# A change to a kernel

A Trainium2 kernel in raw Bass. Each change is traced through the code before it is run; then its result is given, and at the end why.

## The inputs

From the reference program:

~~~python
D_MODEL = 1024
BATCH = 1
SEQ = 512
DEPTH = 2
EPS = 1e-6
ROPE_THETA = 10000.0
NEG = -1e30
TINY = 1e-30
Q_BLOCK = 128
NSA_HEADS = 8
NSA_KV_GROUPS = 2
NSA_HEAD_DIM = 64
CMP_BLOCK = 32
CMP_STRIDE = 16
CMP_HIDDEN = 4 * NSA_HEAD_DIM
SLC_BLOCK = 64
SLC_TOPK = 16
N_LOCAL_FORCED = 2
FORCE_BONUS = 1e4
SLC_Q_BLOCK = 64
WINDOW = 512
MLA_HEADS = 8
MLA_Q_LORA = 256
MLA_KV_LORA = 128
MLA_NOPE = 64
MLA_ROPE = 32
MLA_V = 64
D_FF = 4 * D_MODEL
NSA_Q_COLS = NSA_HEADS * NSA_HEAD_DIM
NSA_KV_COLS = 2 * NSA_KV_GROUPS * NSA_HEAD_DIM
NSA_GATE_COLS = 3 * NSA_HEADS
IN_SPLITS = (NSA_Q_COLS, NSA_KV_COLS, NSA_KV_COLS, NSA_KV_COLS, NSA_GATE_COLS,
             MLA_Q_LORA, MLA_KV_LORA, MLA_ROPE, D_MODEL, D_MODEL)
IN_COLS = sum(IN_SPLITS)
kernel_name = 'hybrid_nsa_mla_gated_block'
_gather_bg = jax.vmap(jax.vmap(lambda t, i: t[i]))
_drawn_inputs = setup_inputs
def setup_inputs(seed: int = 0) -> dict:
    key = jax.random.key(seed)
    ks = jax.random.split(key, 20)
    L = DEPTH
    hd = NSA_HEAD_DIM
    def nrm(k, shape, scale):
        return jax.random.normal(k, shape, jnp.float32) * scale
    def gain(k, shape):
        return 1.0 + nrm(k, shape, 0.02)
    return {
        'x': nrm(ks[0], (BATCH, SEQ, D_MODEL), 1.0),
        'attn_norm': gain(ks[1], (L, D_MODEL)),
        'w_in': nrm(ks[2], (L, D_MODEL, IN_COLS), D_MODEL ** -0.5),
        'cmp_pe': nrm(ks[3], (L, 2, CMP_BLOCK, hd), 0.1),
        'cmp_w1': nrm(ks[4], (L, 2, CMP_BLOCK * hd, CMP_HIDDEN), (CMP_BLOCK * hd) ** -0.5),
        'cmp_w2': nrm(ks[5], (L, 2, CMP_HIDDEN, hd), CMP_HIDDEN ** -0.5),
        'nsa_w_o': nrm(ks[6], (L, NSA_Q_COLS, D_MODEL), NSA_Q_COLS ** -0.5),
        'mla_q_norm': gain(ks[7], (L, MLA_Q_LORA)),
        'mla_kv_norm': gain(ks[8], (L, MLA_KV_LORA)),
        'mla_w_uq': nrm(ks[9], (L, MLA_Q_LORA, MLA_HEADS * (MLA_NOPE + MLA_ROPE)), MLA_Q_LORA ** -0.5),
        'mla_w_ukv': nrm(ks[10], (L, MLA_KV_LORA, MLA_HEADS * (MLA_NOPE + MLA_V)), MLA_KV_LORA ** -0.5),
        'mla_w_o': nrm(ks[11], (L, MLA_HEADS * MLA_V, D_MODEL), (MLA_HEADS * MLA_V) ** -0.5),
        'w_out': nrm(ks[12], (L, D_MODEL, D_MODEL), D_MODEL ** -0.5),
        'mlp_norm': gain(ks[13], (L, D_MODEL)),
        'w_up': nrm(ks[14], (L, D_MODEL, D_FF), D_MODEL ** -0.5),
        'w_down': nrm(ks[15], (L, D_FF, D_MODEL), D_FF ** -0.5),
        'final_norm': gain(ks[16], (D_MODEL,)),
    }
def setup_inputs(seed=0):
    import zlib
    import numpy as np
    out = dict(_drawn_inputs(seed))
    spreads = {}
    factors = {'attn_norm': 8.0,
     'cmp_pe': 2.711,
     'mla_q_norm': 8.0,
     'mla_kv_norm': 8.0,
     'final_norm': 2.846}
    for name, (base, spread) in spreads.items():
        noise = np.random.default_rng([zlib.crc32(name.encode()), seed]).standard_normal(out[name].shape)
        drawn = base * np.exp(spread * noise) if base else spread * noise
        out[name] = jnp.asarray(drawn.astype(out[name].dtype))
    for name, factor in factors.items():
        out[name] = (out[name] * factor).astype(out[name].dtype)
    return out
~~~

## The kernel

This version passes the check below. Parts that the changes do not touch are left out, as marked.

~~~python
from contextlib import ExitStack
import concourse.bass as bass
from concourse import mybir
F32 = mybir.dt.float32
R32 = mybir.dt.float32r
BF16 = mybir.dt.bfloat16
ACT = mybir.ActivationFunctionType
ALU = mybir.AluOpType
AX = mybir.AxisListType
P = 128
L = 2
S = 512
D = 1024
KT = D // P
QT = S // P
HD = 64
# ... lines 17 to 19 left out
NC = 32
# ... lines 21 to 32 left out
UNIT = {item: u for u, item in enumerate(UNITS)}
U_WB = len(UNITS)
U_OUT = U_WB + KT // 2
U_MLP = U_OUT + KT
QUARTERS = 4
U_QUARTER = 2 * KT
NU = U_MLP + QUARTERS * U_QUARTER
SMALL_UNITS = ("W1", "W2K", "W2V")
SMALL = [u for u, item in enumerate(UNITS) if item[0] in SMALL_UNITS]
BIG = [u for u in range(NU) if u not in SMALL]
SN = {u: n for n, u in enumerate(SMALL)}
BN = {u: b for b, u in enumerate(BIG)}
NS, NB = len(SMALL), len(BIG)
# ... lines 46 to 52 left out
WUSED0 = 2
# ... lines 54 to 66 left out
PIECES = 4
FIRST_STEPS = [0, 0, 1, 1, 2, 3, 4, 5, 6, 7, 8, 9]
# ... lines 69 to 71 left out
for n in range(len(DURING) * PIECES):
    at = FIRST_STEPS[n] if n < 3 * PIECES else 11 + (n - 3 * PIECES) * 4 // 3
# ... lines 74 to 103 left out
G_OUT = len(TILES)
G_MLP = G_OUT + KT
NG = G_MLP + QUARTERS * U_QUARTER
GFREE0 = KT + 4
# ... lines 108 to 127 left out
for i in range(STEPS):
# ... lines 129 to 134 left out
        if KEY_STEP[p, e] == i - 1:
            MLO["PE", p, e] = len(MLO)
    for t in EMPTY_AT[i - 2]:
        if t[0] == "MQ":
# ... lines 139 to 144 stand in the diff
    def restart(self):
        self.eng.sem_clear(self.sem)
        self.n = 0
    def mark(self, ins):
        ins.then_inc(self.sem, 1)
        self.n += 1
    def wait(self):
        self.eng.wait_ge(self.sem, self.n)
def build(nc, units, units_n, params, x_in, tables, cf32, cmasks, gates_dram, out):
    ctx = ExitStack()
    with ctx:
        def sb(name, shape, dt):
            return ctx.enter_context(nc.sbuf_tensor(name, shape, dt))
        def bank(name):
            return ctx.enter_context(nc.psum_tensor(name, [P, 512], F32))
        def sem(name):
            return ctx.enter_context(nc.semaphore(name))
        x = sb("x", [P, KT, S], F32)
# ... lines 163 to 168 stand in the diff
            pass
        pcT = sb("pcT", [P, 2, 2, S], R32)
        with nc.sbuf_tensor("narrow", [P, 2, 2, 1024], R32) as narrow:
            with nc.sbuf_tensor("stage_n", [P, 2, 1024], F32) as stage_n:
                pass
        cn = sb("cn", [P, 2, 3, S], R32)
        on = sb("on", [P, 2, 3, S], R32)
        vblk = sb("vblk", [P, 2, 4, P], R32)
        F = sb("F", [P, 8, S], F32)
        E = sb("E", [P, 6, S], F32)
        Y = sb("Y", [P, 2, S], F32)
        rs = sb("rs", [P, S], F32)
        kpe = sb("kpe", [P, S], F32)
        rope = sb("rope", [P, 3, S], F32)
        constf = sb("constf", [P, 2, P], F32)
        constb = sb("constb", [P, 3, P], BF16)
        ones = sb("ones", [P, P], F32)
# ... lines 186 to 188 left out
        rc = sb("rc", [P, 2, QT], F32)
# ... lines 190 to 197 left out
        VN = area[:, 8192:10240].rearrange("p (t b g n) -> p t b g n", t=QT, b=2, g=2)
        MQ = area[:, 0:4096].rearrange("p (s e c n) -> p s e c n", s=2, e=2, c=2)
        MK = area[:, 4096:8192].rearrange("p (s e c n) -> p s e c n", s=2, e=2, c=2)
        MV = [pcT[:, 0, :, :].rearrange("p c n -> p (c n)").rearrange("p (t e n) -> p t e n", t=QT, e=2),
              area[:, 8192:9216].rearrange("p (t e n) -> p t e n", t=QT, e=2)]
        H = area[:, 0:8192].rearrange("p (c m n) -> p c m n", c=2, m=KT)
# ... lines 204 to 206 left out
        kcmp = area_b[:, S + PT_STEP:S + PT_STEP + 4 * NC].rearrange("p (c n) -> p c n", c=2)
        HV = area_b[:, 4352:5376].rearrange("p (c j g n) -> p c j g n", c=2, j=2, g=2)
        ident, mask01 = constf[:, 0, :], constf[:, 1, :].rearrange("p (q n) -> p q n", q=QT)
        identb, causal = constb[:, 0, :], constb[:, 1, :]
# ... lines 211 to 221 stand in the diff
        hid_a, hid_b = F[0:64, 6, 0:256], F[0:64, 6, 256:512]
# ... lines 223 to 230 stand in the diff
        def staged(u):
            return stage_n[:, SN[u] % 2, :] if u in SN else stage[:, BN[u] % 2, :]
        def split_begins(eng, l, u, f=0):
            if u in SN:
                eng.wait_ge(s_wn[SN[u] % 2], l * (8 * NS) + (SN[u] // 2 + 1) * 16)
# ... lines 236 to 241 stand in the diff
            else:
                eng.wait_ge(s_whi, l * NB + f * U_QUARTER + (BN[u] + 1))
        def split_done(eng, l, u, f=0):
            if u in SN:
                eng.wait_ge(s_wlon[SN[u] % 2], l * (NS // 2) + (SN[u] // 2 + 1))
            else:
                eng.wait_ge(s_wlo[BN[u] % 2], l * (NB // 2) + f * KT + (BN[u] // 2 + 1))
        def g_tile(t):
            return PS[BANK[t]]
        def last_tile(n):
            return PS[LAST_BANKS[n % 4]]
        def b_tile(m):
            return (SB + TP)[m % 4]
# ... lines 255 to 280 left out
        s_wfirst, s_hifirst, s_lofirst = sems("s_wfirst", "s_hifirst", "s_lofirst")
        s_w = sems("s_w0", "s_w1")
        s_wn = sems("s_wn0", "s_wn1")
        s_whi, s_whin = sems("s_whi", "s_whin")
        s_wlon = sems("s_wlon0", "s_wlon1")
        s_wlo = sems("s_wlo0", "s_wlo1")
        s_wused = sem("s_wused")
        s_first = sem("s_first")
        s_gfree = sem("s_gfree")
# ... lines 290 to 293 left out
        s_ms, s_rms, s_rec, s_diag, s_spread, s_rs = sems("s_ms", "s_rms", "s_rec", "s_diag", "s_spread", "s_rs")
# ... lines 295 to 297 left out
        s_rhi, s_rlo, s_kl = sems("s_rhi", "s_rlo", "s_kl")
        s_vhi, s_vlo = sems("s_vhi", "s_vlo")
        s_cc, s_tb, s_tbhi, s_tblo = sems("s_cc", "s_tb", "s_tbhi", "s_tblo")
        s_tgT, s_tg, s_gt = sems("s_tgT", "s_tg", "s_gt")
        s_pe1, s_swap, s_kpe = sems("s_pe1", "s_swap", "s_kpe")
        s_csq, s_cms, s_crms, s_cdiag, s_cspread = sems("s_csq", "s_cms", "s_crms", "s_cdiag", "s_cspread")
        s_csum = sem("s_csum")
        s_cf, s_chi, s_clo = sems("s_cf", "s_chi", "s_clo")
        s_ty = sem("s_ty")
        s_gst = sems("s_gst0", "s_gst1")
        s_ald = sems("s_ald0", "s_ald1")
        s_gld = sems("s_gld0", "s_gld1", "s_gld2", "s_gld3", "s_gld4", "s_gld5")
        s_hcp, s_hsum, s_ht, s_hs = sems("s_hcp", "s_hsum", "s_ht", "s_hs")
        s_hT, s_hThi = sems("s_hT", "s_hThi")
        s_kchi = sem("s_kchi")
        s_cs, s_cmax, s_cexp, s_cw = sems("s_cs", "s_cmax", "s_cexp", "s_cw")
        s_cT, s_cThi = sems("s_cT", "s_cThi")
        s_scores, s_max, s_exp, s_rsum, s_scl = sems("s_scores", "s_max", "s_exp", "s_rsum", "s_scl")
        s_trans, s_phi, s_plo = sems("s_trans", "s_phi", "s_plo")
        s_pv = sem("s_pv")
# ... lines 318 to 324 stand in the diff
        s_carry = sem("s_carry")
        s_dvec = sem("s_dvec")
        block = ctx.enter_context(nc.Block())
        @block.sync
        def _(sp):
            def load(n, eng_slot):
                sp.dma_start(stage[:, eng_slot, :], units[bass.ds(n, 1)].rearrange("o p n -> (o p) n")).then_inc(s_w[eng_slot], 16)
# ... lines 332 to 334 left out
            sp.dma_start(stage[:, 0, 0:512], units[0][:, 0:512]).then_inc(s_wfirst, 16)
            sp.dma_start(stage[:, 0, 512:1024], units[0][:, 512:1024]).then_inc(s_w[0], 16)
            for i in range(1, 4):
                sp.dma_start(x[:, 2 * i:2 * i + 2, :], x_in[:, 2 * i:2 * i + 2, :]).then_inc(s_x[i + 1], 16)
            sp.dma_start(stage[:, 1, :], units[1]).then_inc(s_w[1], 16)
            for l in range(L):
                for u in range(U_MLP):
                    if u == U_OUT:
                        sp.wait_ge(s_wused, l * NU + (U_OUT + WUSED0))
# ... lines 344 to 368 left out
        def _(pool):
# ... lines 370 to 376 left out
            for l in range(L):
                def key_rest(br):
                    pool.wait_ge(s_rhi, l * 6 + (br + 1))
                    for gr in range(2):
                        src = F[64 * gr:64 * gr + 64, 4 + (br + 1) % 2, :]
# ... lines 382 to 385 left out
                def scale(j):
# ... lines 387 to 392 left out
                def split_lo(u):
                    split_rounded(pool, l, u)
                    pool.tensor_tensor(wslot(u)[:, 1, :], staged(u), wslot(u)[:, 0, :], ALU.subtract)\
                        .then_inc(s_wlo[BN[u] % 2], 1)
# ... lines 397 to 474 left out
                            mla_query_rest(t[1], t[2])
                    for m in LATE_AT.get(i, []):
                        load_late_gate(m)
                for u in range(U_WB + 2, U_OUT + 1):
# ... lines 479 to 491 stand in the diff
                    .then_inc(s_xs, 1)
            for b in range(1, KT, 2):
                pool.wait_ge(s_find, b // 2 + 1)
                pool.dma_start(out[b], final[b]).then_inc(s_outp, 16)
        @block.scalar
        def _(act):
            def split_hi(l, u, f=0):
                split_begins(act, l, u, f)
                act.activation(wslot(u)[:, 0, :], staged(u), ACT.Copy).then_inc(s_whin if u in SN else s_whi, 1)
            def row_square(n, m):
                if m >= 3:
                    act.wait_ge(s_sqadd, n * KT + (m - 1))
                act.activation(F[:, m % 2 if m > 0 else 2, :], x[:, m, :], ACT.Square).then_inc(s_sq, 1)
            def row_hi(m, gain):
                act.activation(xg[:, 0, m, :], x[:, m, :], ACT.Copy, scale=gain).then_inc(s_xhi, 1)
            def square(n, m, x_ready, gain):
# ... lines 508 to 516 stand in the diff
            for i in range(2):
                act.dma_start(x[:, i, :], x_in[:, i, :]).then_inc(s_x[i], 16)
            act.wait_ge(s_eps, 1)
            act.activation(nmx[:, 0:1], eps, ACT.Sqrt)
            act.wait_ge(s_params, 16)
            for m in range(KT):
                act.wait_ge(s_x[m if m < 2 else m // 2 + 1], 16)
                row_hi(m, par_all[:, PR_ATTN + m:PR_ATTN + m + 1])
                if m == 0:
                    act.wait_ge(s_wfirst, 16)
                    act.activation(wslot(0)[:, 0, 0:512], staged(0)[:, 0:512], ACT.Copy).then_inc(s_hifirst, 1)
                if m == 1:
                    act.wait_ge(s_w[0], 16)
                    act.activation(wslot(0)[:, 0, 512:1024], staged(0)[:, 512:1024], ACT.Copy).then_inc(s_whi, 1)
# ... lines 531 to 535 left out
            for l in range(L):
# ... lines 537 to 558 left out
                def v_hi():
                    act.wait_ge(s_rs, l * 2 + 1)
                    act.wait_ge(s_wused, l * NU + (UNIT["V", 1] + 1 + WUSED0))
                    for tt in range(QT):
                        src = SB[tt // 2][:, 256 * (tt % 2):256 * (tt % 2) + 256].rearrange("p (a n) -> p a n", n=HD)
                        dst = VN[:, tt, :, :, 0:HD].rearrange("p b g n -> p (b g) n")
                        ins = act.activation(dst, src, ACT.Copy, scale=rc[:, 0, tt:tt + 1])
                    ins.then_inc(s_vhi, 1)
                def copies(kind):
                    if kind == 0:
                        act.wait_ge(s_roped, l * 7 + 1)
                        src = F[:, 4, :]
                    else:
                        emptied(("VC", 0))
                        act.wait_ge(s_tb, l * 2 + 1)
                        src = E[:, 0, :]
# ... lines 575 to 593 left out
                def c_root():
                    act.wait_ge(s_cms, l + 1)
                    for kind in range(2):
                        ins = act.activation(crc[:, 1, kind, :], g_tile(("CM", 0))[:, QT * kind:QT * kind + QT], ACT.Sqrt,
                                             scale=1.0 / (128 if kind else 256), bias=eps)
# ... lines 599 to 608 left out
                def hidden_hi(kind):
# ... lines 610 to 614 left out
                    else:
                        dst = HV[:, 0, :, :, :].rearrange("p j g (r n) -> p (j g) r n", n=NC)
                        src = hT.rearrange("p (a n) -> p a n", n=NC).unsqueeze(2).broadcast_to([P, 4, 4, NC])
# ... lines 618 to 621 left out
                def vc_hi():
                    act.wait_ge(s_wused, l * NU + (UNIT["W2V", 0] + 1 + WUSED0))
                    for b in range(4):
                        rows = slice(32 * b, 32 * b + 32)
                        src = g_tile(("W2V", 0))[rows, 0:2 * HD].rearrange("p (g n) -> p g n", g=2)
# ... lines 627 to 670 left out
                def mla_v(p):
                    act.wait_ge(s_pv, l * NHP + V_AFTER[p])
                    act.wait_ge(s_wused, l * NU + (UNIT["MLA", p] + 1 + WUSED0))
                    src = g_tile(("MV", p, 0))[:, :].rearrange("p (a n) -> p a n", n=HD)
# ... lines 675 to 779 left out
                for m in range(KT):
                    if m % 2 == 0:
                        split_hi(l, U_WB + m // 2 + 2)
                    act.wait_ge(s_mg, l * KT + (m + 1))
                    act.activation(H[:, 0, m, :], F[:, 6 + m % 2, :], ACT.Copy).then_inc(s_mghi, 1)
# ... lines 785 to 814 stand in the diff
                act.activation(final[b], turned[b][:, :], ACT.Copy, scale=rc[:, 0, b % QT:b % QT + 1]).then_inc(s_fina, 1)
        @block.vector
        def _(dve):
            chain = Chain(dve, s_dvec)
            def split_lo(l, u, f=0):
                split_rounded(dve, l, u, f)
                dve.tensor_tensor(wslot(u)[:, 1, :], staged(u), wslot(u)[:, 0, :], ALU.subtract)\
                    .then_inc(s_wlon[SN[u] % 2] if u in SN else s_wlo[BN[u] % 2], 1)
            def rest(out_ap, full, scale, hi):
                return dve.scalar_tensor_tensor(out_ap, full, scale, hi, ALU.mult, ALU.subtract)
            def row_sum(n, m):
                dve.wait_ge(s_sq, n * KT + (m + 1))
                if m > 0:
                    if m > 1:
                        dve.wait_ge(s_sqadd, n * KT + m)
                    dve.tensor_tensor(F[:, 2, :], F[:, 2, :], F[:, m % 2, :], ALU.add).then_inc(s_sqadd, 2 if m == 1 else 1)
            def masks():
                dve.wait_ge(s_const, 48)
                dve.tensor_copy(constb[:, :, :].rearrange("p c n -> p (c n)"), F[:, 4, 0:3 * P]).then_inc(s_masks, 1)
# ... lines 834 to 839 left out
            def first_lo(u):
                return dve.tensor_tensor(wslot(u)[:, 1, 0:512], staged(u)[:, 0:512], wslot(u)[:, 0, 0:512], ALU.subtract)
            def second_lo(u):
                return dve.tensor_tensor(wslot(u)[:, 1, 512:1024], staged(u)[:, 512:1024], wslot(u)[:, 0, 512:1024],
                                         ALU.subtract)
# ... lines 845 to 867 left out
            for l in range(L):
# ... lines 869 to 895 left out
                def v_lo():
                    dve.wait_ge(s_vhi, l + 1)
                    for tt in range(QT):
                        src = SB[tt // 2][:, 256 * (tt % 2):256 * (tt % 2) + 256].rearrange("p (a n) -> p a n", n=HD)
# ... lines 900 to 1201 left out
                for m in range(KT):
# ... lines 1203 to 1215 left out
                    dve.tensor_tensor(F[:, 6 + m % 2, :], F[:, 4 + m % 2, :], half_out[m], ALU.add).then_inc(s_mg, 1)
                merged_lo(KT - 1)
                for m in range(KT):
                    dve.wait_ge(s_wused, l * NU + (U_OUT + m + 1 + WUSED0))
                    dve.scalar_tensor_tensor(x[:, m, :], last_tile(m)[:, :], 0.5, x[:, m, :], ALU.mult, ALU.add)\
                        .then_inc(s_gfree, 1)
                    split_lo(l, U_OUT + m + 2)
                    norm_sum(l * 2 + 1, m, par[:, PR_MLP + m:PR_MLP + m + 1])
                def up(f):
                    for m in range(KT):
                        if isinstance(f, int) and m == 0:
                            norm_diagonals(l * 2 + 1)
# ... lines 1228 to 1261 stand in the diff
            dve.reciprocal(rc[:, 0, :], rc[:, 1, :]).then_inc(s_rec, 1)
            dve.wait_ge(s_rec, L * 2 + 1)
            for b in range(1, KT, 2):
                dve.wait_ge(s_turned, b + 1)
                dve.tensor_scalar(final[b], turned[b][:, :], rc[:, 0, b % QT:b % QT + 1], None, ALU.mult).then_inc(s_find, 1)
        @block.tensor
        def _(pe):
            def three(dst, a, b, first, last):
                pe.matmul(dst, a(0), b(0), start=first, stop=False)
                pe.matmul(dst, a(0), b(1), start=False, stop=False)
                return pe.matmul(dst, a(1), b(0), start=False, stop=last)
            def wtile(u, k, width=P):
                return lambda c: wslot(u)[:, c, k * width:(k + 1) * width]
            def rows(t, k):
                return lambda c: t[:, c, k, :]
            def tile(dst, u, t, first=None):
                for k in range(KT):
                    if first is not None:
                        first(k)
                    ins = three(dst, wtile(u, k), rows(t, k), k == 0, k == KT - 1)
                ins.then_inc(s_wused, 1)
# ... lines 1283 to 1291 left out
            for l in range(L):
# ... lines 1293 to 1302 left out
                def values_of(hf):
                    u = UNIT["V", hf]
                    unit(u)
                    for tt in range(QT):
                        dst = SB[tt // 2][:, 256 * (tt % 2):256 * (tt % 2) + 256]
                        for k in range(4):
                            a, b = rows(xg, 4 * hf + k), wtile(u, k, 256)
                            cols = slice(tt * P, (tt + 1) * P)
                            pe.matmul(dst, a(0)[:, cols], b(0), start=hf == 0 and k == 0 and tt % 2 == 0, stop=False,
                                      skip_group_check=True)
                            pe.matmul(dst, a(0)[:, cols], b(1), start=False, stop=False, skip_group_check=True)
                            ins = pe.matmul(dst, a(1)[:, cols], b(0), start=False, stop=hf == 1 and k == 3,
                                            skip_group_check=True)
# ... lines 1316 to 1360 left out
                def compressed_scores(i, piece):
                    dst, q2 = g_tile(("CS", i)), piece // 4
# ... lines 1363 to 1477 left out
                def products(i):
                    t, e, br, qt = JOBS[i]
                    w = (qt + 1) * P
                    dst = score_tile(i)
# ... lines 1482 to 1508 left out
                def values(j):
# ... lines 1510 to 1512 left out
                    dst = O[n % 2]
                    opens = kt == QT - 1 and br == 0
# ... lines 1515 to 1521 left out
                    if nsa and br == 1 and kt == 0:
                        gr, b = t // 2, 2 * (t % 2) + e
                        emptied(("WT", gr))
                        for c in range(2):
                            pe.matmul(dst[:, :], vblk[:, gr, b, :], pcT[:, gr, c, :], start=False, stop=False,
                                      skip_group_check=True)
                    v = VN[:, kt, br, t // 2, :] if nsa else MV[t % 2][:, kt, e, :]
                    for c in range(2):
                        ins = pe.matmul(dst[:, kt * P:S], v, PT[:, slot, c, kt * S:(kt + 1) * S - kt * P],
                                        start=opens and c == 0, stop=closes(j) is not None and c == 1,
                                        skip_group_check=True)
# ... lines 1533 to 1546 left out
                def between(item, piece):
                    name, i = item
                    if name == "GATE":
                        gate(i, piece)
                    elif name == "MLA":
                        mla(i, piece)
                    elif name == "WA":
                        nsa_half(i, piece)
                    else:
                        weights_T(i)
# ... lines 1557 to 1601 left out
                def out_ready(m):
                    unit(U_OUT + m)
                    pe.wait_ge(s_gfree, l * NG + (BEFORE[G_OUT + m] + 1 + GFREE0))
# ... lines 1605 to 1613 left out
                def up(f):
                    for m in range(KT):
                        u = U_MLP + m
                        split_done(pe, l, u, f)
                        pe.wait_ge(s_gfree, l * NG + f * U_QUARTER + (G_MLP + m + 1 + GFREE0 - 4))
                        before = None
                        if isinstance(f, int) and m == 0:
                            before = lambda k: pe.wait_ge(s_xlo, l * 16 + (8 + k + 1))
                        if isinstance(f, int) and m == 1:
                            before = lambda k: spread(l * 2 + 1) if k == 5 else None
# ... lines 1624 to 1636 stand in the diff
                    up(f + 1)
                down(QUARTERS - 1)
            def turn_x(b, ms):
                for m in ms:
                    if b % QT == 0:
                        pe.wait_ge(s_xs, m + 1)
                    ins = pe.transpose(turned[b][:, (m % QT) * P:(m % QT) * P + P],
                                       xs[m][:, (b % QT) * P:(b % QT) * P + P], ident)
# ... lines 1645 to 1651 stand in the diff
            pe.wait_ge(s_sqadd, L * 2 * KT + KT - 1)
            last_squares(F[:, 2, :], True)
            turn_x(0, range(4)).then_inc(s_turned, 1)
            pe.wait_ge(s_sq, L * 2 * KT + KT)
            last_squares(F[:, 1, :], False).then_inc(s_ms, 1)
# ... lines 1657 to 1662 left out
            pe.wait_ge(s_gfree, L * NG + GFREE0)
            turn_x(6, range(4, 8)).then_inc(s_turned, 1)
            pe.wait_ge(s_rms, L * 2 + 1)
            turn_x(7, range(4, 8)).then_inc(s_turned, 1)
def _columns(w, cols):
    import numpy as np
    w = w[:, cols]
    return np.ascontiguousarray(w.reshape(-1, P, w.shape[1]).transpose(1, 0, 2)).reshape(P, -1)
def _units(w):
# ... lines 1672 to 1675 left out
    for l in range(L):
        wi, w1, w2 = w["w_in"][l], w["cmp_w1"][l], w["cmp_w2"][l]
        def put(u, slab):
            dst = narrow[l * NS + SN[u]] if u in SN else slabs[l * NB + BN[u]]
            dst[:, :slab.shape[1]] = slab
# ... lines 1681 to 1699 left out
        put(UNIT["W2K", 0], _columns(w2[0], np.concatenate([r(64), r(64)])))
        put(UNIT["W2V", 0], _columns(w2[1], r(64)))
        for p in range(PAIRS):
            head = np.concatenate([r(96), r(80, 96), r(64, 80)])
            uq = _columns(w["mla_w_uq"][l], np.concatenate([192 * p + head, 192 * p + 96 + head]))
            kv = [256 * p + 128 * e + o + r(64) for o in (0, 64) for e in range(2)]
            put(UNIT["MLA", p], np.concatenate([uq, _columns(w["mla_w_ukv"][l], np.concatenate(kv))], axis=1))
        for i in range(KT // 2):
            for u, name in ((UNIT["WA", i], "nsa_w_o"), (U_WB + i, "mla_w_o")):
                put(u, np.concatenate([_columns(w[name][l], r(128 * m, 128 * m + 128)) for m in (2 * i, 2 * i + 1)], axis=1))
        for m in range(KT):
            c = r(128 * m, 128 * m + 128)
# ... lines 1712 to 1718 stand in the diff
    cols = []
    for l in range(L):
        for name in ("attn_norm", "mlp_norm", "mla_q_norm", "mla_kv_norm"):
            cols.append(w[name][l].reshape(-1, P).T)
# ... lines 1723 to 1725 left out
    return np.ascontiguousarray(np.concatenate(cols, axis=1))
def _constants():
    import numpy as np
    def angles(d):
        inv = np.float32(10000.0) ** (-np.arange(0, d, 2, dtype=np.float32) / np.float32(d))
# ... lines 1731 to 1757 left out
    ins = {k: nc.dram_tensor(k, v.shape, mb.dt.from_np(v.dtype), kind="ExternalInput").ap() for k, v in arrays.items()}
# ... lines 1759 to 1764 left out
~~~

## The check

Each version is built for the chip and then run in the instruction-level simulator with its race detector on. The run must end, and the outputs must be finite and agree with the reference within bounds. A version can fail by a data race, a semaphore race, a deadlock, NaN or inf, wrong values, a read of memory that it has not written, or a refusal by the build. The simulator fills memory that was never written with NaN and refuses most reads of bytes that still belong to an earlier tile.

## Change 1, to the kernel above

~~~diff
--- before.py
+++ after.py
@@ -139,6 +139,12 @@
             MLO[t] = len(MLO)
 NMHI, NMLO = len(MHI), len(MLO)
 AREA = 10240
+SUPERS = KT // 2
+HALF = S // 2
+A11, A12, A22, S1, S2, S3, S4 = range(7)
+B11, B22, B21, T1, T2, T3, T4 = range(7)
+PRODUCTS = [(A11, B11, 2, 0), (S2, T2, 2, 1), (S1, T1, 1, 0), (S3, T3, 3, 0), (A12, B21, 0, 1), (S4, B22, 0, 0),
+            (A22, T4, 1, 1)]
 class Chain:
     def __init__(self, eng, sem):
         self.eng, self.sem, self.n = eng, sem, 0
@@ -163,6 +169,11 @@
         stage = sb("stage", [P, 2, 1024], F32)
         wsplit = sb("wsplit", [P, 2, 2, 1024], R32)
         xg = sb("xg", [P, 2, KT, S], R32)
+        with nc.sbuf_tensor("halves", [P, 2, SUPERS, 7, HALF], R32) as halves:
+            with nc.sbuf_tensor("dsplit", [P, 2, 2, 7, 2, P], R32) as dsplit:
+                with nc.sbuf_tensor("wsum", [P, 4, 2 * P], F32) as wsum0:
+                    with nc.sbuf_tensor("upair", [P, 2, HALF], F32) as upair:
+                        pass
         area = sb("area", [P, AREA], R32)
         area_b = sb("area_b", [P, 2 * 2 * PT_LEN], R32)
         with nc.sbuf_tensor("csq", [P, 3, S], F32) as csq:
@@ -211,11 +222,15 @@
         cmask = constb[:, 2, :].rearrange("p (q n) -> p q n", q=QT)
         cosN, sinN, tabM = rope[:, 0, :], rope[:, 1, :], rope[:, 2, :]
         cosR, sinR = Y[:, 0, :], Y[:, 1, :]
+        wsum = [wsum0[:, :, :], E[:, 4:6, :].rearrange("p a (b n) -> p (a b) n", b=2)]
+        mixed = [F[:, 4:8, :].rearrange("p a (b n) -> p (a b) n", b=2), E[:, 0:4, :].rearrange("p a (b n) -> p (a b) n", b=2)]
+        U2, U3, U4, U1 = upair[:, 0, :], upair[:, 1, :], kpe[:, 0:HALF], kpe[:, HALF:S]
         G = [bank("G0"), bank("G1")]
         SB = [bank("S0"), bank("S1")]
         TP = [bank("T0"), bank("T1")]
         O = [bank("O0"), bank("O1")]
         PS = G + TP + O
+        SETS = [[G[0], G[1], O[0], O[1]], [SB[0], SB[1], TP[0], TP[1]]]
         def sems(*names):
             return [sem(n) for n in names]
         eps = small[:, 0, 16:17]
@@ -223,8 +238,8 @@
         maskrow = F[:, 7, :]
         tbf = E[:, 3:5, :].rearrange("p a n -> p (a n)")
         half_out = [E[:, 4, :], E[:, 5, :], Y[:, 0, :], Y[:, 1, :], rs[:, :], kpe[:, :], E[:, 0, :], E[:, 1, :]]
-        xs = [E[:, 0, :], E[:, 1, :], E[:, 2, :], E[:, 3, :], E[:, 4, :], E[:, 5, :], rs[:, :], kpe[:, :]]
-        turned = SB[0:1] + TP + G + O + SB[1:2]
+        xs = [E[:, 0, :], E[:, 1, :], E[:, 2, :], E[:, 3, :], rope[:, 0, :], rope[:, 1, :], rs[:, :], rope[:, 2, :]]
+        turned = G + O[0:1] + TP + SB + O[1:2]
         final = [F[:, 4, :], F[:, 5, :], F[:, 6, :], F[:, 7, :], F[:, 0, :], F[:, 1, :], Y[:, 0, :], Y[:, 1, :]]
         def wslot(u):
             return narrow[:, SN[u] % 2] if u in SN else wsplit[:, BN[u] % 2]
@@ -236,6 +251,11 @@
             else:
                 eng.wait_ge(s_w[BN[u] % 2], l * (8 * NB) + f * (16 * KT) + (BN[u] // 2 + 1) * 16)
             eng.wait_ge(s_wused, l * NU + f * U_QUARTER + (earlier(u) + 1 + WUSED0))
+        def down_landed(eng, l, k, f):
+            b = BN[U_MLP + KT + k]
+            eng.wait_ge(s_w[b % 2], l * (8 * NB) + f * (16 * KT) + (b // 2 + 1) * 16)
+        def down_slot(k):
+            return BN[U_MLP + KT + k] % 2
         def split_rounded(eng, l, u, f=0):
             if u in SN:
                 eng.wait_ge(s_whin, l * NS + (SN[u] + 1))
@@ -318,7 +338,9 @@
         s_ohi, s_ofree, s_olo = sems("s_ohi", "s_ofree", "s_olo")
         s_mready, s_mhi, s_mlo = sems("s_mready", "s_mhi", "s_mlo")
         s_mab, s_mg, s_mghi, s_mglo = sems("s_mab", "s_mg", "s_mghi", "s_mglo")
-        s_hsq, s_hhi, s_hlo = sems("s_hsq", "s_hhi", "s_hlo")
+        s_hsq, s_hmix, s_hpart, s_hhi, s_hlo = sems("s_hsq", "s_hmix", "s_hpart", "s_hhi", "s_hlo")
+        s_mixpart, s_sumpart, s_wsum, s_dhi = sems("s_mixpart", "s_sumpart", "s_wsum", "s_dhi")
+        s_p1, s_prod, s_u1, s_u2, s_u, s_xp = sems("s_p1", "s_prod", "s_u1", "s_u2", "s_u", "s_xp")
         s_xs, s_turned, s_fina, s_find = sems("s_xs", "s_turned", "s_fina", "s_find")
         s_out, s_outp = sems("s_out", "s_outp")
         s_stand = sem("s_stand")
@@ -479,13 +501,52 @@
                     split_lo(u)
                     if u - U_WB - 2 < 2:
                         load_late_gate(6 + u - U_WB - 2)
+                def full_square(f, m):
+                    p = m // 2
+                    pool.wait_ge(s_gfree, l * NG + f * U_QUARTER + (G_MLP + m + 1 + GFREE0))
+                    if p >= 2:
+                        pool.wait_ge(s_hlo, l * (QUARTERS * SUPERS) + f * SUPERS + (p - 1))
+                    y = Y[:, m % 2, :].rearrange("p (b n) -> p b n", b=2)
+                    pool.tensor_tensor(mixed[p % 2][:, 2 * (m % 2):2 * (m % 2) + 2, :], y, y, ALU.mult).then_inc(s_hsq, 1)
+                def mixtures(f, p):
+                    b = mixed[p % 2]
+                    b12, b11, b22, b21, t1, t2, t3, t4 = (b[:, i, :] for i in range(8))
+                    pool.wait_ge(s_hsq, l * (QUARTERS * KT) + f * KT + (2 * p + 2))
+                    pool.tensor_tensor(t1, b12, b11, ALU.subtract).then_inc(s_mixpart, 1)
+                    pool.tensor_tensor(t3, b22, b12, ALU.subtract)
+                    pool.wait_ge(s_mixpart, l * (QUARTERS * KT) + f * KT + (2 * p + 1))
+                    pool.tensor_tensor(t2, b22, t1, ALU.subtract).then_inc(s_mixpart, 1)
+                    pool.wait_ge(s_mixpart, l * (QUARTERS * KT) + f * KT + (2 * p + 2))
+                    pool.tensor_tensor(t4, b21, t2, ALU.subtract).then_inc(s_hmix, 1)
+                def weight_sums(f, k):
+                    w = stage[:, down_slot(k), :].rearrange("p (a n) -> p a n", a=4)
+                    a21, a11, a12, a22 = (w[:, i, :] for i in range(4))
+                    s1, s2, s3, s4 = (wsum[k % 2][:, i, :] for i in range(4))
+                    down_landed(pool, l, k, f)
+                    pool.tensor_tensor(s1, a21, a22, ALU.add).then_inc(s_sumpart, 1)
+                    pool.tensor_tensor(s3, a11, a21, ALU.subtract)
+                    pool.wait_ge(s_sumpart, l * (QUARTERS * 2 * KT) + f * (2 * KT) + (2 * k + 1))
+                    pool.tensor_tensor(s2, s1, a11, ALU.subtract).then_inc(s_sumpart, 1)
+                    pool.wait_ge(s_sumpart, l * (QUARTERS * 2 * KT) + f * (2 * KT) + (2 * k + 2))
+                    pool.tensor_tensor(s4, a12, s2, ALU.subtract).then_inc(s_wsum, 1)
+                def common_sums(f, s):
+                    pool.wait_ge(s_u, l * (QUARTERS * KT) + f * KT + (2 * s + 1))
+                    pool.tensor_tensor(x[:, 2 * s, :], x[:, 2 * s, :], kpe[:, :], ALU.add).then_inc(s_xp, 1)
+                    x2 = x[:, 2 * s + 1, :].rearrange("p (b n) -> p b n", b=2)
+                    pool.wait_ge(s_u, l * (QUARTERS * KT) + f * KT + (2 * s + 2))
+                    pool.tensor_tensor(x2, x2, U3.unsqueeze(1).broadcast_to([P, 2, HALF]), ALU.add).then_inc(s_xp, 1)
                 with pool.Fori(0, QUARTERS) as f:
                     for m in range(KT):
-                        pool.wait_ge(s_gfree, l * NG + f * U_QUARTER + (G_MLP + m + 1 + GFREE0))
-                        if m >= 2:
-                            pool.wait_ge(s_hlo, l * (QUARTERS * KT) + f * KT + (m - 1))
-                        pool.tensor_tensor(F[:, m % 2, :], Y[:, m % 2, :], Y[:, m % 2, :], ALU.mult)\
-                            .then_inc(s_hsq, 1)
+                        full_square(f, m)
+                        if m % 2 == 1:
+                            mixtures(f, m // 2)
+                        if m in (5, 6):
+                            weight_sums(f, m - 5)
+                    for s in range(SUPERS):
+                        for k in (2 * s + 2, 2 * s + 3):
+                            if k < KT:
+                                weight_sums(f, k)
+                        common_sums(f, s)
             for m in range(KT):
                 pool.wait_ge(s_gfree, L * NG + (GFREE0 - KT + m + 1))
                 pool.tensor_scalar(xs[m], x[:, m, :], par_all[:, L * NPAR + m:L * NPAR + m + 1], 1.0, ALU.mult, ALU.mult)\
@@ -508,9 +569,9 @@
                 act.wait_ge(s_gfree, x_ready)
                 row_square(n, m)
                 row_hi(m, gain)
-            def root(n):
+            def root(n, at=SB[1]):
                 act.wait_ge(s_ms, n + 1)
-                act.activation(rc[:, 1, :], SB[1][:, 0:QT], ACT.Sqrt, scale=1.0 / D, bias=eps).then_inc(s_rms, 1)
+                act.activation(rc[:, 1, :], at[:, 0:QT], ACT.Sqrt, scale=1.0 / D, bias=eps).then_inc(s_rms, 1)
             def spread(n):
                 act.wait_ge(s_spread, n + 1)
                 act.activation(rs[:, :], SB[0][:, :], ACT.Copy).then_inc(s_rs, 1)
@@ -785,30 +846,66 @@
                 for m in range(KT):
                     split_hi(l, U_OUT + m + 2)
                     square(l * 2 + 1, m, l * NG + (G_OUT + m + 1 + GFREE0), par[:, PR_MLP + m:PR_MLP + m + 1])
+                def down_hi(f, k):
+                    down_landed(act, l, k, f)
+                    act.wait_ge(s_wused, l * NU + f * U_QUARTER + (U_MLP + KT + k - (10 if k < 2 else 2) + 1 + WUSED0))
+                    raw = stage[:, down_slot(k), 2 * P:8 * P].rearrange("p (a b n) -> p a b n", a=3, b=2)
+                    act.activation(dsplit[:, k % 2, 0, A11:S1, :, :], raw, ACT.Copy).then_inc(s_dhi, 1)
+                    if k >= 2 and k % 2 == 0:
+                        first_product(f, k // 2 - 1)
+                    act.wait_ge(s_wsum, l * (QUARTERS * KT) + f * KT + (k + 1))
+                    act.activation(dsplit[:, k % 2, 0, S1:, :, :], wsum[k % 2].rearrange("p a (b n) -> p a b n", b=2), ACT.Copy)\
+                        .then_inc(s_whi, 1)
+                def first_product(f, s):
+                    act.wait_ge(s_p1, l * (QUARTERS * SUPERS) + f * SUPERS + (s + 1))
+                    if s > 0:
+                        act.wait_ge(s_xp, l * (QUARTERS * KT) + f * KT + (2 * s - 1))
+                    act.activation(U1, SETS[s % 2][2][:, 0:HALF], ACT.Copy).then_inc(s_u1, 1)
+                def next_up_hi(f, m):
+                    u = U_MLP + U_QUARTER + m
+                    act.wait_ge(s_w[BN[u] % 2], l * (8 * NB) + f * (16 * KT) + (BN[u] // 2 + 1) * 16)
+                    act.wait_ge(s_wused, l * NU + f * U_QUARTER + (u - 10 + 1 + WUSED0))
+                    act.activation(wslot(u)[:, 0, :], staged(u), ACT.Copy).then_inc(s_whi, 1)
+                def halves_hi(f, p):
+                    act.wait_ge(s_hsq, l * (QUARTERS * KT) + f * KT + (2 * p + 2))
+                    act.activation(halves[:, 0, p, B11:T1, :], mixed[p % 2][:, 1:4, :], ACT.Copy).then_inc(s_hpart, 1)
+                    act.wait_ge(s_hmix, l * (QUARTERS * SUPERS) + f * SUPERS + (p + 1))
+                    act.activation(halves[:, 0, p, T1:, :], mixed[p % 2][:, 4:8, :], ACT.Copy).then_inc(s_hhi, 1)
                 def up(f):
                     for m in range(KT):
                         if isinstance(f, int) and m == 0:
                             root(l * 2 + 1)
-                        split_hi(l, U_MLP + m + 2, f)
+                        if m < KT - 2:
+                            split_hi(l, U_MLP + m + 2, f)
+                        else:
+                            down_hi(f, m + 2 - KT)
                         if isinstance(f, int) and m == 0:
                             spread(l * 2 + 1)
-                        act.wait_ge(s_gfree, l * NG + f * U_QUARTER + (G_MLP + m + 1 + GFREE0))
-                        act.activation(H[:, 0, m, :], Y[:, m % 2, :], ACT.Square).then_inc(s_hhi, 1)
+                        if m % 2 == 1:
+                            halves_hi(f, m // 2)
                 up(0)
                 with act.Fori(0, QUARTERS - 1) as f:
-                    for m in range(KT):
-                        split_hi(l, U_MLP + KT + m + 2, f)
+                    for k in range(2, KT):
+                        down_hi(f, k)
+                    for m in range(2):
+                        next_up_hi(f, m)
+                        if m == 0:
+                            first_product(f, SUPERS - 1)
                     up(f + 1)
                 for m in range(KT):
-                    if m < KT - 2 or m == KT - 2 and l < L - 1:
-                        split_hi(l, NU - KT + m + 2)
+                    if m < KT - 2:
+                        down_hi(QUARTERS - 1, m + 2)
+                    elif m == KT - 2:
+                        if l < L - 1:
+                            split_hi(l, NU)
+                        first_product(QUARTERS - 1, SUPERS - 1)
                     act.wait_ge(s_gfree, (l + 1) * NG + (GFREE0 - KT + m + 1))
                     row_square(l * 2 + 2, m)
                     if l < L - 1:
                         row_hi(m, nextgain[:, m:m + 1])
                 if l < L - 1:
                     split_hi(l, NU + 1)
-            root(L * 2)
+            root(L * 2, O[1])
             act.wait_ge(s_rec, L * 2 + 1)
             for b in range(0, KT, 2):
                 act.wait_ge(s_turned, b + 1)
@@ -1228,34 +1325,99 @@
                             split_lo(l, U_MLP + m + 2, f)
                             dve.wait_ge(s_rs, l * 2 + 2)
                         dve.wait_ge(s_wused, l * NU + f * U_QUARTER + (U_MLP + m + 1 + WUSED0))
+                        if m >= 2:
+                            dve.wait_ge(s_hsq, l * (QUARTERS * KT) + f * KT + (m - 1))
                         dve.scalar_tensor_tensor(Y[:, m % 2, :], last_tile(m)[:, :], 0.0, rs[:, :], ALU.max, ALU.mult)\
                             .then_inc(s_gfree, 1)
-                        if not (isinstance(f, int) and m == 0):
+                        if m >= KT - 2:
+                            down_raw_lo(f, m + 2 - KT)
+                            down_sum_lo(f, m + 2 - KT)
+                        elif not (isinstance(f, int) and m == 0):
                             split_lo(l, U_MLP + m + 2, f)
-                        dve.wait_ge(s_hhi, l * (QUARTERS * KT) + f * KT + (m + 1))
-                        dve.wait_ge(s_hsq, l * (QUARTERS * KT) + f * KT + (m + 1))
-                        dve.tensor_tensor(H[:, 1, m, :], F[:, m % 2, :], H[:, 0, m, :], ALU.subtract).then_inc(s_hlo, 1)
-                def down(f, k, splits=True):
-                    dve.wait_ge(s_wused, l * NU + f * U_QUARTER + (U_MLP + KT + k + 1 + WUSED0))
-                    dve.tensor_tensor(x[:, k, :], x[:, k, :], last_tile(k)[:, :], ALU.add).then_inc(s_gfree, 1)
-                    if splits:
-                        split_lo(l, U_MLP + KT + k + 2, f)
-                up(0)
-                with dve.Fori(0, QUARTERS - 1) as f:
-                    for k in range(KT):
-                        down(f, k)
-                    up(f + 1)
-                for k in range(KT):
-                    down(QUARTERS - 1, k, k < KT - 2)
-                    if k == KT - 2 and l < L - 1:
-                        split_rounded(dve, l, NU)
-                        first_lo(NU).then_inc(s_lofirst, 1)
-                        second_lo(NU).then_inc(s_wlo[BN[NU] % 2], 1)
+                        if m % 2 == 0 and m > 0:
+                            halves_lo(f, m // 2 - 1)
+                    halves_lo(f, SUPERS - 1)
+                def halves_lo(f, p):
+                    dve.wait_ge(s_hpart, l * (QUARTERS * SUPERS) + f * SUPERS + (p + 1))
+                    dve.tensor_tensor(halves[:, 1, p, B11:T1, :], mixed[p % 2][:, 1:4, :], halves[:, 0, p, B11:T1, :], ALU.subtract)
+                    dve.wait_ge(s_hhi, l * (QUARTERS * SUPERS) + f * SUPERS + (p + 1))
+                    dve.tensor_tensor(halves[:, 1, p, T1:, :], mixed[p % 2][:, 4:8, :], halves[:, 0, p, T1:, :], ALU.subtract)\
+                        .then_inc(s_hlo, 1)
+                def down_raw_lo(f, k):
+                    dve.wait_ge(s_dhi, l * (QUARTERS * KT) + f * KT + (k + 1))
+                    raw = stage[:, down_slot(k), 2 * P:8 * P].rearrange("p (a b n) -> p a b n", a=3, b=2)
+                    dve.tensor_tensor(dsplit[:, k % 2, 1, A11:S1, :, :], raw, dsplit[:, k % 2, 0, A11:S1, :, :], ALU.subtract)
+                def down_sum_lo(f, k):
+                    u = U_MLP + KT + k
+                    split_rounded(dve, l, u, f)
+                    dve.tensor_tensor(dsplit[:, k % 2, 1, S1:, :, :], wsum[k % 2].rearrange("p a (b n) -> p a b n", b=2),
+                                      dsplit[:, k % 2, 0, S1:, :, :], ALU.subtract).then_inc(s_wlo[BN[u] % 2], 1)
+                def product(f, s, n):
+                    dve.wait_ge(s_prod, l * (QUARTERS * 4 * SUPERS) + f * (4 * SUPERS) + (4 * s + n))
+                def pair(f, s, between):
+                    b, a, c, d = SETS[s % 2]
+                    product(f, s, 1)
+                    dve.wait_ge(s_u1, l * (QUARTERS * SUPERS) + f * SUPERS + (s + 1))
+                    dve.tensor_tensor(U2, U1, c[:, HALF:S], ALU.add).then_inc(s_u2, 1)
+                    between()
+                    product(f, s, 2)
+                    dve.wait_ge(s_u2, l * (QUARTERS * SUPERS) + f * SUPERS + (s + 1))
+                    dve.tensor_tensor(U4, U2, a[:, 0:HALF], ALU.add).then_inc(s_u, 1)
+                    product(f, s, 3)
+                    dve.tensor_tensor(U3, U2, d[:, 0:HALF], ALU.add).then_inc(s_u, 1)
+                def pair_first(f, s):
+                    at = l * (QUARTERS * KT) + f * KT + 2 * s
+                    product(f, s, 4)
+                    dve.wait_ge(s_xp, at + 1)
+                    dve.tensor_tensor(x[:, 2 * s, :], x[:, 2 * s, :], SETS[s % 2][0][:, :], ALU.add).then_inc(s_gfree, 1)
+                def pair_second(f, s):
+                    at = l * (QUARTERS * KT) + f * KT + 2 * s
+                    dve.wait_ge(s_wused, l * NU + f * U_QUARTER + (U_MLP + KT + 2 * s + 2 + WUSED0))
+                    dve.wait_ge(s_xp, at + 2)
+                    dve.tensor_tensor(x[:, 2 * s + 1, :], x[:, 2 * s + 1, :], SETS[s % 2][1][:, :], ALU.add).then_inc(s_gfree, 1)
+                def last_row(k):
                     if l < L - 1:
                         row_sum(l * 2 + 2, k)
                         row_lo(l * 2 + 2, k, nextgain[:, k:k + 1])
                     elif k < KT - 1:
                         row_sum(l * 2 + 2, k)
+                def next_unit_lo():
+                    split_rounded(dve, l, NU)
+                    first_lo(NU).then_inc(s_lofirst, 1)
+                    second_lo(NU).then_inc(s_wlo[BN[NU] % 2], 1)
+                up(0)
+                with dve.Fori(0, QUARTERS - 1) as f:
+                    for s in range(SUPERS):
+                        if s < SUPERS - 1:
+                            down_raw_lo(f, 2 * s + 2)
+                            pair(f, s, lambda: down_sum_lo(f, 2 * s + 2))
+                        else:
+                            pair(f, s, lambda: split_lo(l, U_MLP + U_QUARTER, f))
+                        pair_first(f, s)
+                        pair_second(f, s)
+                        if s < SUPERS - 1:
+                            down_raw_lo(f, 2 * s + 3)
+                            down_sum_lo(f, 2 * s + 3)
+                        else:
+                            split_lo(l, U_MLP + U_QUARTER + 1, f)
+                    up(f + 1)
+                for s in range(SUPERS):
+                    f = QUARTERS - 1
+                    if s < SUPERS - 1:
+                        down_raw_lo(f, 2 * s + 2)
+                        pair(f, s, lambda: down_sum_lo(f, 2 * s + 2))
+                    else:
+                        pair(f, s, next_unit_lo if l < L - 1 else lambda: None)
+                    pair_first(f, s)
+                    if s < SUPERS - 1:
+                        pair_second(f, s)
+                        down_raw_lo(f, 2 * s + 3)
+                        down_sum_lo(f, 2 * s + 3)
+                        last_row(2 * s)
+                    else:
+                        last_row(2 * s)
+                        pair_second(f, s)
+                    last_row(2 * s + 1)
                 if l < L - 1:
                     split_lo(l, NU + 1)
             dve.wait_ge(s_rms, L * 2 + 1)
@@ -1624,13 +1786,40 @@
                         tile(last_tile(m)[:, :], u, xg, before)
                         if isinstance(f, int) and m == 0:
                             mean_square(l * 2 + 1)
+                def product(s, n, h, pp):
+                    i, j, bank_, side = PRODUCTS[n]
+                    dst = SETS[s % 2][bank_][:, side * HALF:side * HALF + HALF]
+                    opens = h == 0 and pp == 0 and bank_ not in [q[2] for q in PRODUCTS[:n]]
+                    ends_ = h == 1 and pp == 1
+                    wt, rhs = lambda c: dsplit[:, h, c, i, pp, :], lambda c: halves[:, c, 2 * h + pp, j, :]
+                    pe.matmul(dst, wt(0), rhs(0), start=opens, stop=False, skip_group_check=True)
+                    pe.matmul(dst, wt(0), rhs(1), start=False, stop=False, skip_group_check=True)
+                    ins = pe.matmul(dst, wt(1), rhs(0), start=False, stop=ends_, skip_group_check=True)
+                    if ends_ and n == 0:
+                        ins.then_inc(s_p1, 1)
+                    if ends_ and n in (1, 2, 3, 5):
+                        ins.then_inc(s_prod, 1)
+                    return ins
                 def down(f):
-                    for m in range(KT):
-                        u = U_MLP + KT + m
-                        split_done(pe, l, u, f)
-                        pe.wait_ge(s_gfree, l * NG + f * U_QUARTER + (G_MLP + KT + m + 1 + GFREE0 - 4))
-                        tile(last_tile(m)[:, :], u, H,
-                             (lambda k: pe.wait_ge(s_hlo, l * (QUARTERS * KT) + f * KT + (k + 1))) if m == 0 else None)
+                    for k in range(KT):
+                        s, h = k // 2, k % 2
+                        split_done(pe, l, U_MLP + KT + k, f)
+                        if k == 0:
+                            pe.wait_ge(s_gfree, l * NG + f * U_QUARTER + (G_MLP + KT - 1 + GFREE0))
+                        if h == 0 and s >= 2:
+                            pe.wait_ge(s_gfree, l * NG + f * U_QUARTER + (G_MLP + KT + 2 * (s - 2) + 2 + GFREE0))
+                        if s == 0:
+                            for pp in range(2):
+                                pe.wait_ge(s_hlo, l * (QUARTERS * SUPERS) + f * SUPERS + (2 * h + pp + 1))
+                                for n in range(len(PRODUCTS)):
+                                    if k == 0 and pp == 0 and PRODUCTS[n][2] == 3:
+                                        pe.wait_ge(s_gfree, l * NG + f * U_QUARTER + (G_MLP + KT + GFREE0))
+                                    ins = product(s, n, h, pp)
+                        else:
+                            for n in range(len(PRODUCTS)):
+                                for pp in range(2):
+                                    ins = product(s, n, h, pp)
+                        ins.then_inc(s_wused, 1)
                 up(0)
                 with pe.Fori(0, QUARTERS - 1) as f:
                     down(f)
@@ -1645,7 +1834,7 @@
                 return ins
             def last_squares(src, first):
                 for tt in range(QT):
-                    ins = pe.matmul(SB[1][:, tt:tt + 1], src[:, tt * P:(tt + 1) * P], ones[:, 0:1],
+                    ins = pe.matmul(O[1][:, tt:tt + 1], src[:, tt * P:(tt + 1) * P], ones[:, 0:1],
                                     start=first and tt == 0, stop=not first, skip_group_check=True)
                 return ins
             pe.wait_ge(s_gfree, L * NG + (GFREE0 - KT + 7))
@@ -1712,7 +1901,11 @@
             put(U_OUT + m, _columns(w["w_out"][l], c))
             for f in range(QUARTERS):
                 put(U_MLP + f * U_QUARTER + m, _columns(w["w_up"][l], D * f + c))
-                put(U_MLP + f * U_QUARTER + KT + m, _columns(w["w_down"][l][D * f:D * f + D], c))
+                s, h = m // 2, m % 2
+                down = w["w_down"][l][D * f:D * f + D]
+                put(U_MLP + f * U_QUARTER + KT + m, np.concatenate(
+                    [down[128 * (4 * h + 2 * pp + j):128 * (4 * h + 2 * pp + j) + 128, 128 * (2 * s + i):128 * (2 * s + i) + 128]
+                     for i, j in ((1, 0), (0, 0), (0, 1), (1, 1)) for pp in range(2)], axis=1))
     return slabs, narrow
 def _params(w):
     import numpy as np
~~~

### Trace

1. The diff, hunk by hunk.
 - Constants: `PRODUCTS`, seven (A, B, bank, side) entries.
 - `halves`, `dsplit`, `wsum0`, `upair`: opened and closed before `area`, so they overlay later tensors.
 - `wsum`, `mixed`, `U1..U4` on E, F, kpe; `SETS` of four banks; new `xs` and `turned`.
 - `down_landed`, `down_slot`; semaphores s_hmix to s_xp.
 - Pool: squares, mixtures, weight sums, `common_sums`.
 - Scalar: `down_hi`, `first_product`, `next_up_hi`, `halves_hi`, `root(at)`.
 - Vector: `halves_lo`, `down_raw_lo`, `down_sum_lo`, `pair`, `pair_first`, `pair_second`.
 - Tensor: `product`, new `down`; `last_squares` into O[1].
 - Host: the w_down packing.

2. Space. halves is 2*4*7*256*4 = 57344 B, dsplit 28672, wsum0 4096, upair 2048: together 92160 B. They overlay `area` (40960), `area_b`, `pcT` (8192) and `narrow` (16384). `PT_LEN` is left out. The slice `kt * S:(kt + 1) * S - kt * P` reaches 1664 at kt=3; if that is the length, area_b is 26624 B and `stage_n` starts at exactly 92160. The prefetch buffer then lies outside the overlay, as does vblk. The overlaid H is read by the output projection. The first halves write waits on s_hsq, which follows s_gfree of up tiles 0 and 1, hence all projection tiles. Any constant kept in area_b cannot be judged from the printed lines.

3. Algebra. `full_square` puts even m in rows 0,1 and odd m in rows 2,3, named b12, b11, b22, b21, so the left columns are column block 2. Pool forms t1=b12-b11, t2=b22-t1, t3=b22-b12, t4=b21-t2. The weights give s1=a21+a22, s2=s1-a11, s3=a11-a21, s4=a12-s2. Even row: kpe = [U4|U1] plus bank 0 = [S4·B22 | A12·B21], giving C12 and C11. Odd row: U3 on both sides plus bank 1 = [S1·T1 | A22·T4], giving C22 and C21, the reversed sign of t4 turning the usual subtraction into an addition. The host rows `4 * h + 2 * pp + j` match `halves[:, c, 2 * h + pp, j, :]`, and its order a21, a11, a12, a22 matches `2 * P:8 * P`. Values are right.

4. PSUM bits. `opens` is true for the first product of each bank, h=0, pp=0. Bank 2: A11·B11 opens the left side; S2·T2 follows with start=False and finds cleared bits, so it overwrites. Banks 1, 3, 0 open with n=2, 3, 4; sides n=6 and n=5 follow. For s=0 the loop is pp outer, still with n in order. Sound by the Trainium skill's PSUM page on `first_mm`.

5. Mixed and Y slots. Does Pool overwrite `mixed[0]` at m=4 too soon? It waits s_hlo for pair 0, which Vector gives at m=2 after Scalar's s_hhi. At m=6 it waits for pair 1, given at m=4. Vector's rewrite of Y at m=2 waits s_hsq 1. Counts: s_hsq 8 per quarter, s_mixpart 8, s_sumpart 16, s_hlo 4, s_u and s_xp 8; each matches its multiplier.

6. Weight slots. `down_hi` at k=0 waits s_wused U_MLP-1: the previous quarter's k=6, last reader of dsplit slot 0. At k=2 it waits k=0. `next_up_hi` waits U_MLP+7+m, the last up tile in that wsplit slot. Pool rewrites wsum[0] for k=2 after k=2 landed; the loader's release of the stage slot is in lines left out.

7. Deadlock? Scalar k=2 waits s_p1 (tensor k=1, whose low parts are ready in `up`), then s_wsum 3, which Pool issues before `common_sums(f, 0)`. Vector's `down_sum_lo(f, 2)` inside `pair` has that s_whi. Pool's `weight_sums(f, 4)` needs the stage slot of k=2, released in that same `pair`; `weight_sums(f, 5)` needs k=3, split after `pair_second(f, 0)`, whose s_xp is already posted. In the last quarter `split_hi(l, NU)` waits for k=6, already fed. No cycle shows.

8. U buffers. U1 for s=1 waits s_xp 1, Pool's kpe read for s=0. U4 and U3 are rewritten after `pair_first` and `pair_second` waited s_xp. U2 is read on Vector after s_u2. x[2s] is added by Pool, then by Vector behind s_xp. Ordered.

9. Bank reuse. SETS[0] at s=2 waits gfree +2 of `down`, SETS[1] at s=3 waits +4. `up(f+1)` tile 0 waits five down evacuations, meaning G0 of s=2 is read; tile 1 waits six, G1. `LAST_BANKS` is left out, but the separate wait before bank 3 fits G0, G1, O0, O1. At the tail, turned[0]=G0 starts after seven evacuations, turned[6]=S1 after all, turned[7]=O1 after s_rms. The new xs rows in rope avoid wsum and U. These close.

10. Reads inside a set being filled. `if ends_ and n == 0:` gives s_p1 at the last A11·B11 matmul. Next on the tensor queue is n=1, `(S2, T2, 2, 1)`: three matmuls into columns 256:512 of the same bank for s=0 (pp=1), six for s≥1. Scalar meanwhile runs `act.activation(U1, SETS[s % 2][2][:, 0:HALF], ACT.Copy)` after s_p1 and, for s > 0, an s_xp of the set before. Does anything hold n=1 back? Between n=0 and n=1 of k odd the tensor code has no wait; s_u1 is awaited by Vector only. So a Scalar read and tensor writes of bank O0 (s=0) or T0 (s=1), all quadrants, are unordered.

11. Is that harmless because the columns differ? The Trainium skill's PSUM page says no: a TensorE write with a ScalarE or VectorE read on one bank × quadrant collides even on disjoint columns, and the guard must be per bank. Scalar may be late, but for s=0 in a quarter nothing forces it past n=1, and no semaphore decides it.

12. Other cases of the kind. `U4` reads `a[:, 0:HALF]` (bank 1) after s_prod 2, while n=6 writes bank 1's right side later, with no wait on s_u. Again unordered. `c[:, HALF:S]` is read after n=1, and nothing more enters bank 2 in that set, so it closes. Bank 3 has one product and closes. Bank 0 is read after n=5, its last product, and closes.

13. Weighing. Arithmetic, counts, slots and the wait graph hold on the printed lines. What remains is the half-bank handoff: Scalar reads one half of SETS bank 2 while the tensor engine fills the other, and Vector does the same in bank 1. By bytes the accesses are disjoint; by bank they are unordered and collide. The first is met at s=0 of the first `down`. The forecast is a PSUM bank conflict reported as a data race, with a real chance of a pass if the detector compares bytes only.

Verdict before the run: it fails with a data race (chance of passing: 46 in 100).

### Result

The version failed with a data race.

~~~text
PsumBankConflict: PSUM bank conflict (core 0): Activation READ(O0) and the earlier PE WRITE(O0) both use PSUM bank 6, partitions 0-31, and nothing orders them: the earlier instruction is PE instruction #2379 and engine Activation is only synchronized with PE instructions through #2376.
Prior Instruction I-10958 :  PE Matmult out=[dt.float32@O0_set+256:[[512, 128], [1, 256]]] in=[dt.float32r@halves_set+6400:[[14336, 128], [1, 256]], dt.float32r@dsplit_set+6528:[[7168, 128], [1, 128]]] start_tensor_calc=False stop_tensor_calc=True tile_size=(128, 128) tile_position=(0, 0)  update:S[s_prod]++1
Current Instruction I-3071 : ACT Activation wait:S[s_p1]>=R[Activation_tmp_3068] out=[dt.float32@kpe_set+256:[[512, 128], [1, 256]]] in=[dt.float32@O0_set:[[512, 128], [1, 256]], 0, 1, 0] func=ActivationFunctionType.Copy  update:S[s_u1]++1
~~~

## Trying a fix

Steps 10 and 12 found it. PE #2379, columns 256 on of O0, is the last n=1 matmul at s=0 (`s_prod`); the Activation read into `kpe+256` is `U1`, synchronized only through #2376, the `s_p1` matmul. `U4` has step 12's slip in bank 1.

~~~diff
--- before.py
+++ after.py
@@ -858,5 +858,5 @@
                         .then_inc(s_whi, 1)
                 def first_product(f, s):
-                    act.wait_ge(s_p1, l * (QUARTERS * SUPERS) + f * SUPERS + (s + 1))
+                    act.wait_ge(s_prod, l * (QUARTERS * 4 * SUPERS) + f * (4 * SUPERS) + (4 * s + 1))
                     if s > 0:
                         act.wait_ge(s_xp, l * (QUARTERS * KT) + f * KT + (2 * s - 1))
@@ -1361,5 +1361,5 @@
                     dve.tensor_tensor(U2, U1, c[:, HALF:S], ALU.add).then_inc(s_u2, 1)
                     between()
-                    product(f, s, 2)
+                    dve.wait_ge(s_wused, l * NU + f * U_QUARTER + (U_MLP + KT + 2 * s + 2 + WUSED0))
                     dve.wait_ge(s_u2, l * (QUARTERS * SUPERS) + f * SUPERS + (s + 1))
                     dve.tensor_tensor(U4, U2, a[:, 0:HALF], ALU.add).then_inc(s_u, 1)
@@ -1796,6 +1796,4 @@
                     pe.matmul(dst, wt(0), rhs(1), start=False, stop=False, skip_group_check=True)
                     ins = pe.matmul(dst, wt(1), rhs(0), start=False, stop=ends_, skip_group_check=True)
-                    if ends_ and n == 0:
-                        ins.then_inc(s_p1, 1)
                     if ends_ and n in (1, 2, 3, 5):
                         ins.then_inc(s_prod, 1)
~~~

`s_prod` at 4s+1 marks n=1, the last write to bank 2 of the set; `s_wused` at k=2s+1 marks n=6, the last write to bank 1. Each half is then read from a finished bank. The tensor engine gains no wait, and unit 2s+1 was split before `pair(f, s)`, so no cycle appears. Both counters rise only on the tensor engine. The remaining risk is a later fault, such as an overlay, in lines left out. Chance of passing: 77 in 100.

The patched version passed the check.

The pass confirms that the two later waits remove the reported conflict and leave no other failure in the check; the patched version was not run on a chip. The patch cures the fault. The wait for `U4` was tested only together with the one for `U1`. It gives up computing `U4` and `U3` while n=6 still runs. `product(f, s, 3)` then adds no order, and `s_p1` stays declared but unused.

## Why change 1 failed

The deciding rule, bank and quadrant rather than address, stands in the message and in the Trainium skill's PSUM page. That page measures TensorE-write against ScalarE-read as a collision even at disjoint columns, with wrong read data, so a chip would be harmed whenever the accesses overlap in time. Before the change each `down` tile had a bank to itself, and Vector read it after `s_wused`, posted on the tile's last matmul.

The trace in hindsight. The forecast was right. Steps 10 and 11 decided it, and both hold.

Step 1's list is loose: `wsum[0]` lies in `wsum0`, and U2 and U3 lie in `upair`, not in E, F or kpe.

The bank-1 fault of step 12 had no report of its own, since the failing run stopped at the first conflict; the patched version mends it by the same rule. The result settles step 13's doubt: the detector compares banks, not only bytes. The patched version keeps the arithmetic of step 3 and passes, and it keeps the waits of steps 5, 7 and 8 except that Scalar waits on s_prod in place of s_p1 and Vector reads for U4 after s_wused. Step 2 guessed `PT_LEN`, step 6 left the stage-slot release open, and step 9 inferred `LAST_BANKS`, which stands in lines left out.

To carry over. When two products share a PSUM bank by column halves on the same quadrants, check that the semaphore letting ScalarE or VectorE read or write one half is posted after the last matmul into the other half, or that the tensor engine waits for that access before it writes the other half.
